# A change to a kernel

A Trainium2 kernel in raw Bass. Each change is traced through the code before it is run; then its result is given, and at the end why.

## The inputs

From the reference program:

~~~python
D_MODEL = 1024
BATCH = 1
SEQ = 512
DEPTH = 1
GRID_W = 64
ATT_HEADS = 8
ATT_KV_HEADS = 2
ATT_HEAD_DIM = 64
ATT_WIDTH = ATT_HEADS * ATT_HEAD_DIM
ATT_KV_WIDTH = ATT_KV_HEADS * ATT_HEAD_DIM
Q_BLOCK = 128
ROPE_THETA = 10000.0
HG_HEADS = 4
HG_DK = 128
HG_DV = 128
HG_WIDTH_K = HG_HEADS * HG_DK
HG_WIDTH_V = HG_HEADS * HG_DV
HG_CHUNK = 64
N_BRANCH = 2
IN_SPLITS = (ATT_WIDTH, ATT_KV_WIDTH, ATT_KV_WIDTH,
             HG_WIDTH_K, HG_WIDTH_K, HG_WIDTH_K, HG_WIDTH_V, HG_WIDTH_V,
             N_BRANCH * D_MODEL)
IN_WIDTH = sum(IN_SPLITS)
PEER_HEADS = 8
PEER_NKEYS = 128
PEER_N_EXPERTS = PEER_NKEYS * PEER_NKEYS
PEER_DKEY = 256
PEER_TOPK = 16
PEER_TOKEN_BLOCK = 128
PLE_DIM = 256
EPS = 1e-6
DEPTH_2 = 2
MIX_A = D_MODEL // 2
RET_HEADS = 4
RET_HEAD_DIM = (D_MODEL - MIX_A) // RET_HEADS
RET_WIDTH = RET_HEADS * RET_HEAD_DIM
IN_COLS = 2 * MIX_A + 4 * RET_WIDTH
CONV_WIDTH = 31
RET_CHUNK = 128
ROPE_BASE = 10000.0
S5_GROUP = 16
S5_STATE = 64
def setup_inputs(seed=0):
    out = dict(first_inputs(seed))
    for name, value in second_inputs(seed + 1).items():
        if name != "x":
            out[name + "_2"] = value
    return out
def setup_inputs(seed=0):
    import zlib
    import numpy as np
    out = dict(_drawn_inputs(seed))
    spreads = {}
    factors = {'norm_mix': 3.305,
     'q_norm': 8.0,
     'k_norm': 8.0,
     'hg_lb_raw': 6.599,
     'hg_out_norm': 11.364,
     'norm_ffn': 20.522,
     'norm_ple': 200.0,
     'conv_b_2': 8.0,
     'cln_g_2': 48.471,
     'cln_b_2': 200.0,
     's5_lam_re_2': 200.0,
     'norm_g_2': 4.999,
     'ada_b_2': 3.746,
     's5_lam_im_2': 64.0,
     's5_log_step_2': 64.0,
     's5_b_re_2': 64.0,
     's5_b_im_2': 64.0,
     's5_c_re_2': 64.0,
     's5_c_im_2': 64.0,
     's5_d_2': 3.492,
     'w_glu_a_2': 3.038,
     'w_glu_b_2': 8.0}
    for name, (base, spread) in spreads.items():
        noise = np.random.default_rng([zlib.crc32(name.encode()), seed]).standard_normal(out[name].shape)
        drawn = base * np.exp(spread * noise) if base else spread * noise
        out[name] = jnp.asarray(drawn.astype(out[name].dtype))
    for name, factor in factors.items():
        out[name] = (out[name] * factor).astype(out[name].dtype)
    return out
~~~

## The kernel

This version passes the check below. Parts that the changes do not touch are left out, as marked.

~~~python
from contextlib import ExitStack
import numpy as np
import concourse.bass as bass
from concourse import mybir
F32 = mybir.dt.float32
U32 = mybir.dt.uint32
ALU = mybir.AluOpType
ACT = mybir.ActivationFunctionType
AX = mybir.AxisListType
P = 128
S = 512
D = 1024
KT = D // P
TT = S // P
EPS = 1e-6
LN_EXP = "natural_log_exp_and_others"
AH, AKV, AD = 8, 2, 64
GH, GD = 4, 128
GC, GB = 64, 16
NCH, NBL = S // GC, GC // GB
PH, PK, PN, PX = 8, 16, 128, 128 * 128
# ... lines 22 to 25 left out
SG, SC, SP = 64, 16, 64
ST = 8
# ... lines 28 to 121 left out
        self.nc, self.dram, self.stages, self.spent = nc, dram, 0, []
    def const(self, name):
        at, n = CONST_AT[name]
        return self.dram["consts"][:, at:at + n]
    def col(self, name, at=0, n=None):
        a, k = COL_AT[name]
        return self.cols[:, a + at:a + at + (k - at if n is None else n)]
class Stage:
# ... lines 130 to 132 left out
        self.sems, self.core = [], core
# ... lines 134 to 143 left out
    def sb(self, name, shape, dt=F32):
        return self.ctx.enter_context(self.nc.sbuf_tensor(name + self.tag, shape, dt))
    def ps(self, name, shape):
        return self.ctx.enter_context(self.nc.psum_tensor(name + self.tag, shape, F32))
    def sem(self, name):
        self.sems.append(self.nc.alloc_semaphore(name + self.tag))
# ... lines 150 to 156 left out
class Norm:
    def __init__(self, core, st, gain, sq, ms, landed, name="norm", rstd=None):
        self.core, self.gain, self.sq, self.ms, self.landed = core, gain, sq, ms, landed
# ... lines 160 to 162 left out
    def scalar(self, act):
# ... lines 164 to 168 left out
        inverse_root(act, self.rstd, self.ms, D, self.core.eps[:, 0:1], self.logged, 0).then_inc(self.rooted, 1)
# ... lines 170 to 183 left out
class Sums:
    def __init__(self, core, st, ms, sq=None, some=slice(0, S)):
        self.core, self.ms, self.order, self.some = core, ms, range(KT), some
        self.sq = st.sb("sums_sq", [P, 2, S]) if sq is None else sq
        self.squared, self.summed, self.logged = (st.sem(x) for x in ("sums_squared", "sums_summed", "sums_logged"))
    def square(self, act, k):
        if k >= 2:
            act.wait_ge(self.summed, k - 1)
        act.activation(self.sq[:, k % 2, self.some], self.core.xT[:, self.order[k], self.some], ACT.Square).then_inc(self.squared, 1)
    def add(self, pe, k):
        pe.wait_ge(self.squared, k + 1)
        pe.matmul(self.ms, self.core.mats["ones"][:, :], self.sq[:, k % 2, self.some], start=(k == 0), stop=(k == KT - 1)).then_inc(self.summed, 1)
# ... lines 196 to 199 left out
    def __init__(self, core, st, gain, bias=None, out=None):
        self.core, self.gain, self.bias, self.out = core, gain, bias, core.hT if out is None else out
# ... lines 202 to 215 left out
def fetch_first(core, sp, rows):
    core.firsts += 1
    sp.dma_start(core.first[:, :], rows).then_inc(core.first_landed, 16)
class Feed:
    def __init__(self, core, st, made, through, chunks, following):
        self.core, self.made, self.through, self.chunks, self.following = core, made, through, chunks, following
        self.ring = st.sb("ring", [P, 2, 2048])
        self.landed = [st.sem("w_landed0"), st.sem("w_landed1")]
        self.first = core.firsts
    def load(self, sp):
        for c in range(1, len(self.chunks)):
            if c >= 3:
                sp.wait_ge(self.made, self.through[c - 2])
            sp.dma_start(self.ring[:, (c - 1) % 2, :], self.chunks[c]).then_inc(self.landed[(c - 1) % 2], 16)
# ... lines 230 to 232 left out
    def chunk(self, pe, c, wait):
        if c == 0:
            if wait:
                pe.wait_ge(self.core.first_landed, 16 * self.first)
# ... lines 237 to 240 left out
def block_of(core, name, i):
    return core.dram[name][i * P:(i + 1) * P, :]
class Views:
    def __init__(self, whole):
        self.whole, self.at = whole, 0
    def __call__(self, *shape):
        n = int(np.prod(shape))
        flat = self.whole[:, self.at:self.at + n]
        self.at += n
        if len(shape) == 1:
            return flat
        names = "abcde"[:len(shape)]
        return flat.rearrange(f"p ({' '.join(names)}) -> p {' '.join(names)}", **dict(zip(names, shape)))
# ... lines 254 to 256 left out
def chunk_of(n):
# ... lines 258 to 261 left out
    first, job = (0, 0) if n < JOB_UA else (19, JOB_GATE1) if n < JOB_UH else (25, JOB_OUT)
    return first + (n - job) // 2, (n - job) % 2
def first_mixer(core, following):
    dram = core.dram
    n = 2 * GH
    W = NCH * NBL
    with Stage(core) as st:
# ... lines 269 to 277 stand in the diff
        reset = st.sb("reset", [P, 2, S])
        causal = st.sb("causal", [P, 2, GC])
        c_row = st.sb("c_row", [P, D])
        work = st.sb("work", [P, 12064])
        ada = mg[:, KT:2 * KT, :].rearrange("p (s x) c -> p s (x c)", x=2)
        cut = Views(work)
# ... lines 284 to 289 left out
        cut = Views(work)
# ... lines 291 to 297 left out
        at = sqh.rearrange("p (d t c) -> p d t c", d=2, t=TT)
# ... lines 299 to 309 left out
        w_landed, last_landed = [st.sem(f"w_landed{s}") for s in range(2)], st.sem("last_landed")
        last_chunk = kf[:, :, :, :].rearrange("p d h s -> p (d h s)")[:, 0:2048]
        ada_landed = [st.sem(f"ada_landed{s}") for s in range(4)]
        (tables, c_landed, c_silu, multiplied, made, taken, added, merged, lb_step, lb_max, lb_exp) = (st.sem(x) for x in (
# ... lines 314 to 316 left out
        (scored, unit_step, maxed, expd, scaled, transposed, copied, mixed, out_done) = (st.sem(x) for x in (
# ... lines 318 to 323 left out
        ident, ones = core.mats["ident"], core.mats["ones"]
# ... lines 325 to 328 left out
        def _(sp):
# ... lines 330 to 332 left out
            sp.dma_start(core.cols[:, :], dram["cols"][:, :]).then_inc(cols_landed, 16)
# ... lines 334 to 337 left out
            sp.dma_start(ring[1][:, :], chunks[1]).then_inc(w_landed[1], 16)
            sp.dma_start(cs[:, 0, :], core.const("cos_att")).then_inc(tables, 16)
            sp.dma_start(cs[:, 1, :], core.const("sin_att")).then_inc(tables, 16)
            sp.dma_start(reset[:, :, :], core.const("reset").rearrange("p (d s) -> p d s", d=2)).then_inc(tables, 16)
            sp.dma_start(causal[:, :, :], core.const("causal").rearrange("p (d t c) -> p d t c", d=2, t=TT)[:, :, 0, :]).then_inc(tables, 16)
            for c in range(2, 28):
                sp.wait_ge(made, last_job[c - 2] + 1)
# ... lines 345 to 350 stand in the diff
        def _(pool):
            w = dram["ada_w"]
            pool.dma_start(c_row[:, :], dram["c_row"][:, :].partition_broadcast(P)).then_inc(c_landed, 16)
            pool.wait_ge(x_landed[KT // 2 - 1], 16)
            for m in range(N_ADA):
                if m >= 4:
                    pool.wait_ge(multiplied, m - 3)
                pool.dma_start(ada[:, m % 4, :], w[m // 2 * P:(m // 2 + 1) * P, m % 2 * D:(m % 2 + 1) * D]).then_inc(ada_landed[m % 4], 16)
        def place(u):
# ... lines 360 to 368 left out
        def _(pe):
# ... lines 370 to 376 left out
            def job(x):
# ... lines 378 to 380 left out
                elif j == 0:
                    pe.wait_ge(w_landed[c % 2], 16 * ((c + 1) // 2))
# ... lines 383 to 437 left out
            def transposes(u):
                pe.wait_ge(scaled, u + 1)
                if u >= 2:
                    pe.wait_ge(copied, u - 1)
# ... lines 442 to 444 left out
            def mix(j):
                pe.wait_ge(copied, 8 * j + 8)
# ... lines 447 to 473 left out
            def turn_keys(h):
                pe.wait_ge(k_ready, 2 * h + 1)
                if h == 0:
                    pe.wait_ge(copied, 32)
# ... lines 478 to 483 left out
            def score(h):
                pe.wait_ge(k_ready, 2 * h + 2)
                if h:
                    pe.wait_ge(o_logged, h)
                for d in range(2):
                    for n_ in range(NCH // 2 * NBL * 2):
                        c, i = n_ // (2 * NBL) * 2 + n_ % 2, n_ // 2 % NBL
                        r_ = GC * (c % 2)
                        last = pe.matmul(pa[r_:r_ + GC, d, c // 2, GB * i:GB * (i + 1)], kk[:, d, c, i, :],
                                         qd[:, d, c * GC + GB * i:c * GC + GB * (i + 1)], start=True, stop=True,
                                         skip_group_check=True)
                last.then_inc(a_scores, 1)
# ... lines 496 to 510 left out
            def inside(h):
# ... lines 512 to 516 left out
                for t in range(TT):
                    pe.matmul(po[:, t * P:(t + 1) * P], hv[:, t, h * P:(h + 1) * P], atb[:, t, :], start=(t == 0), stop=False,
                              skip_group_check=True)
            def across(h, lo, hi):
# ... lines 521 to 526 left out
                if hi == NCH:
                    last.then_inc(o_done, 1)
# ... lines 529 to 552 left out
            pe.wait_ge(y_ready, GH)
# ... lines 554 to 562 left out
        def _(act):
# ... lines 564 to 566 left out
            def take_square(x, i):
                take(x, sq[:, i, :], ACT.Square).then_inc(squared, 1)
                act.activation(qk[:, i, :], acc[:, x % 2, :], ACT.Copy).then_inc(taken, 1)
# ... lines 570 to 587 left out
            act.activation(v, bank[:, 5, :].rearrange("p (t c) -> p t c", t=TT), ACT.Copy).then_inc(v_ready, 1)
# ... lines 589 to 591 left out
            for i in range(n):
                take(JOB_F + i, kf[:, i // GH, i % GH, :], ACT.Sigmoid).then_inc(taken, 1)
            for h in range(GH):
                take(JOB_HQ + h, hq[:, h, :], ACT.Silu).then_inc(taken, 1)
            def copy(u):
# ... lines 597 to 600 left out
                act.activation(probT[:, :, a, t * P:(t + 1) * P], bank[:, 2 + u % 2, :].rearrange("p (b q) -> p b q", b=TT),
                               ACT.Copy).then_inc(copied, 1)
            def out(x):
                j, a = divmod(x, 2)
                act.wait_ge(mixed, j + 1)
                act.activation(ya[64 * a:64 * a + 64, j, :], bank[64 * a:64 * a + 64, 4 + a, :], ACT.Copy).then_inc(out_done, 1)
            def take_later(x):
                if x < JOB_G:
                    half, pair = divmod(x - JOB_HV, 2)
                    act.wait_ge(made, x + 1)
                    act.activation(hv[:, 2 * pair:2 * pair + 2, half * 256:(half + 1) * 256],
                                   acc[:, x % 2, :].rearrange("p (t c) -> p t c", t=2), ACT.Copy).then_inc(taken, 1)
# ... lines 613 to 665 left out
            def root_out(h):
                act.wait_ge(o_done, h + 1)
                act.activation(sqh, po, ACT.Square).then_inc(o_squared, 1)
            def invert_out(h):
                act.wait_ge(o_summed, h + 1)
                act.activation(rstd, pn, ACT.Ln, scale=1.0 / GD, bias=core.eps[:, 0:1]).then_inc(o_logged, 1)
# ... lines 672 to 709 left out
        def _(dve):
# ... lines 711 to 750 left out
            dve.wait_ge(tables, 64)
# ... lines 752 to 758 left out
            def forget(i):
                d, h = divmod(i, GH)
                dve.wait_ge(taken, JOB_F + i + 1)
                dve.tensor_scalar(lf[:, d, h, :], kf[:, d, h, :], r[:, 5, i:i + 1], r[:, 4, i:i + 1], ALU.mult, ALU.add).then_inc(forgot, 1)
                dve.wait_ge(forgot, i + 1)
                dve.tensor_scalar(kf[:, d, h, :], lf[:, d, h, :], -1.0, 1.0, ALU.mult, ALU.add).then_inc(kept, 1)
# ... lines 765 to 817 left out
            def gates_two(h):
# ... lines 819 to 822 left out
                dve.tensor_tensor(kd[:, :, :], kd[:, :, :], kf[:, :, h, :], ALU.mult).then_inc(k_ready, 1)
# ... lines 824 to 831 left out
            def mask(h):
                dve.wait_ge(a_scores, h + 1)
                if h:
                    dve.wait_ge(o_done, h)
# ... lines 836 to 841 left out
            def states(h, lo, hi):
                dve.wait_ge(kv_made, 2 * h + (1 if lo == 0 else 2))
                for x in range(lo, hi):
                    for d in range(2):
                        c, _ = chunk(d, x)
                        if x == 0:
                            if h:
                                dve.wait_ge(o_done, h)
# ... lines 850 to 924 left out
QUAD, TOK = 4, 32
RING, EARLY = 9, 8
DONE = 3 * P
def sequence():
    first = [[(0, 0), (0, 1), (0, 2), (0, 3)], [(0, 4), (0, 5), (1, 0), (1, 1)], [(0, 6), (0, 7), (1, 2), (1, 3)],
             [(0, 8), (0, 9), (1, 4), (1, 5)]]
    first += [[(0, 10 + i), (1, 6 + i), (2, i), (3, i)] for i in range(6)]
    first += [[(1, 12), (2, 6), (2, 7), (3, 6)], [(1, 13), (2, 8), (3, 7), (3, 8)], [(1, 14), (2, 9), (2, 10), (3, 9)],
              [(1, 15), (2, 11), (3, 10), (3, 11)], [(2, 12), (2, 13), (3, 12), (3, 13)], [(2, 14), (2, 15), (3, 14), (3, 15)]]
    out = [[(0, j, s) for j, s in group] for group in first]
    for su in range(1, len(SUPERS)):
        out += [[(su, j, s) for j in range(QUAD)] for s in range(PK)]
    return out[:-1] + [out[-1][0:2], out[-1][2:3], out[-1][3:4]]
def pick_times():
    counts = {-1: 8, 0: 4, 1: 4}
    counts.update({3 + i: 1 + i % 2 for i in range(11)})
    todo = [(u, part) for u in range(QUAD * len(SUPERS)) for part in range(4)]
    times, g = {}, -1
    while todo:
        n = counts.get(g, 1 if g >= 14 else 0)
        times[g], todo = todo[:n], todo[n:]
        g += 1
    return times
def slots(groups):
    queue, found, filled = [(s, None) for s in range(EARLY)], [], [0] * RING
    for g, group in enumerate(groups):
        if g == PK:
            queue = [(s, -1) for s in range(EARLY, RING)] + queue
# ... lines 953 to 967 left out
def peer(core, following):
    groups, times = sequence(), pick_times()
    slot = slots(groups)
    at_group = {what: g for g, parts in times.items() for what in parts}
    starts = [sum(len(x) for x in groups[:g]) for g in range(len(groups))]
# ... lines 973 to 980 stand in the diff
        v, ixf = st.sb("v", [P, 2, PK]), st.sb("ixf", [P, 2, PK])
        ix = st.sb("ix", [P, 2, PK], U32)
        hit = st.sb("hit", [P, 2, PK, PK])
        cand, left = hit[:, 0, :, :], hit[:, 1, :, :]
        best = st.sb("best", [P, PK])
        pos = st.sb("pos", [P, PK], U32)
        part = st.sb("part", [P, 2, PK], U32)
        partf, name = st.sb("partf", [P, 2, PK]), st.sb("name", [P, 2, PK])
        ex = st.sb("ex", [P, PK])
# ... lines 990 to 996 stand in the diff
        pt = st.ps("pt", [P, S])
        ps = st.ps("ps", [P, 2, PN])
# ... lines 999 to 1005 stand in the diff
        w_proj = core.hT[:, 0:4, :].rearrange("p k s -> p (k s)")
        pT = core.hT[:, 4:6, :]
        proj_landed, gate_landed, rooted, lift_normed, lift_made, lift_taken, lifted, lift_step = (st.sem(n) for n in (
# ... lines 1009 to 1011 left out
        w_landed = [st.sem(f"w_landed{s}") for s in range(4)]
        pair_landed = [st.sem(f"pair_landed{s}") for s in range(RING)]
        (tables, made, taken, transposed, copied, scored, sc_ready, keyed, v_step, picked, summing, expd, dotted, gelu_done, wt_ready,
         diag_ready, used, tile_out, back, added, normed, first_made, first_taken, squared, summed, logged, spread_set) = (st.sem(n) for n in (
             "tables", "made", "taken", "transposed", "copied", "scored", "sc_ready", "keyed", "v_step", "picked", "summing", "expd",
             "dotted", "gelu_done", "wt_ready", "diag_ready", "used", "tile_out", "back", "added",
             "normed", "first_made", "first_taken", "squared", "summed", "logged", "spread_set"))
        block = st.block()
# ... lines 1020 to 1027 stand in the diff
        next_at = late + PK
        def y(t, k):
# ... lines 1030 to 1046 stand in the diff
            sp.dma_start(w_proj, block_of(core, "w_ple", 1)).then_inc(proj_landed, 16)
            sp.dma_start(pT, core.dram["pT"].rearrange("p (k s) -> p k s", k=2)).then_inc(proj_landed, 16)
            for c in range(1, KT // 2):
                sp.wait_ge(lift_made, 4 * c - 1)
                sp.dma_start(core.first[:, :], block_of(core, "w_ple", c + 1)).then_inc(gate_landed, 16)
# ... lines 1052 to 1054 left out
        def _(pool):
            chosen = 0
            for n, (su, j, s) in enumerate(x for group in groups for x in group):
                if QUAD * su + j + 1 > chosen:
                    chosen = QUAD * su + j + 1
                    pool.wait_ge(picked, chosen)
                at, before, _ = slot[n]
                if before == -1:
                    pool.wait_ge(made, 2 * PH)
# ... lines 1064 to 1070 stand in the diff
        def _(pe):
            def project_first(i):
# ... lines 1073 to 1079 stand in the diff
                    last = pe.matmul(acc[:, i // 4, i % 4 * P:(i % 4 + 1) * P], ring[i // 2][:, k * 256 + i % 2 * P:k * 256 + (i % 2 + 1) * P],
                                     core.hT[:, k, 0:P], start=(k == 0), stop=(k == KT - 1), skip_group_check=True)
                if i % 4 == 3:
                    last.then_inc(first_made, 1)
            def project_rest(i):
                if i < 2:
                    pe.wait_ge(first_taken, i + 1)
                else:
                    pe.wait_ge(taken, i - 1)
                for k in range(KT):
                    if i == 0:
                        pe.wait_ge(normed, KT + k + 1)
                    last = pe.matmul(acc[:, i % 2, P:S], ring[i // 2][:, k * 256 + i % 2 * P:k * 256 + (i % 2 + 1) * P], core.hT[:, k, P:S],
                                     start=(k == 0), stop=(k == KT - 1))
                last.then_inc(made, 1)
# ... lines 1095 to 1101 stand in the diff
                                     core.hT[:, k, :], start=(k == 0), stop=(k == KT - 1))
                last.then_inc(made, 1)
            def score(u):
                t, g = SUPERS[u // QUAD]
                if u < QUAD:
                    pe.wait_ge(first_taken, 2)
                else:
                    pe.wait_ge(taken, 8 * g + 8)
                if u:
                    pe.wait_ge(sc_ready, u)
                for q in range(2):
                    for hh in range(QUAD):
                        i, some = 2 * (QUAD * g + hh) + q, slice(t * P + u % QUAD * TOK, t * P + (u % QUAD + 1) * TOK)
# ... lines 1115 to 1131 stand in the diff
                for n in range(2):
                    pe.wait_ge(tile_out, 2 * t + n + 1)
                    if t:
                        pe.wait_ge(added, 2 * t - 1 + n)
                    for k in range(4):
                        last = pe.transpose(acc[:, n, k * P:(k + 1) * P], y(t, 4 * n + k), ident[:, :])
# ... lines 1138 to 1169 left out
            def last_sums():
                for n in range(2):
                    pe.wait_ge(squared, 3 + n)
                    for k in range(4 * n, 4 * n + 4):
                        last = pe.matmul(pt[:, DONE:], core.mats["ones"][:, :], plain[:, k * P:(k + 1) * P],
                                         start=(k == 0), stop=(k == KT - 1))
# ... lines 1176 to 1188 stand in the diff
            for g, group in enumerate(groups):
                for i, (su, j, s) in enumerate(group):
                    t = SUPERS[su][0]
                    if t >= 2 and (t, j) not in begun:
                        pe.wait_ge(tile_out, 2 * t - 2)
                pe.wait_ge(diag_ready, starts[g] + len(group))
                for half in range(2):
                    for i, (su, j, s) in enumerate(group):
# ... lines 1197 to 1216 stand in the diff
                    sums_done()
                if g in lift_at:
                    gate(lift_at[g])
# ... lines 1220 to 1227 left out
        def _(act):
            def take_first(b):
                act.wait_ge(first_made, b + 1)
                act.activation(qT[:, 4 * b:4 * b + 4, 0:P], acc[:, b, :].rearrange("p (i s) -> p i s", i=4), ACT.Copy).then_inc(first_taken, 1)
            def take_rest(i):
                act.wait_ge(made, i + 1)
                act.activation(qT[:, i, P:S], acc[:, i % 2, P:S], ACT.Copy).then_inc(taken, 1)
            def project(i):
                act.wait_ge(made, i + 1)
                act.activation(qT[:, i, :], acc[:, i % 2, :], ACT.Copy).then_inc(taken, 1)
            def score(u):
                act.wait_ge(scored, u + 1)
# ... lines 1240 to 1249 stand in the diff
            def out(t, g):
                act.wait_ge(used, g)
                for half in range(2):
                    act.activation(qT[:, KT + 4 * half:KT + 4 * half + 4, t * P:(t + 1) * P],
                                   po[:, t % 2, half * 512:(half + 1) * 512].rearrange("p (k s) -> p k s", k=4), ACT.Copy).then_inc(tile_out, 1)
# ... lines 1255 to 1257 left out
            def lift(n):
# ... lines 1259 to 1261 left out
                act.activation(shut(n), acc[:, 0, 0:DONE], ACT.Sigmoid).then_inc(lift_taken, 1)
                act.wait_ge(lift_made, 2 * n + 2)
                act.activation(qT[:, n, :], acc[:, 1, :], ACT.Copy).then_inc(lift_taken, 1)
# ... lines 1265 to 1280 stand in the diff
                size = len(group)
                act.wait_ge(dotted, starts[g] + size)
                act.activation(ge[:, g % 4, 0:size], a[:, g % 4, 0:size], ACT.Gelu_apprx_tanh).then_inc(gelu_done, 1)
                act.wait_ge(wt_ready, g + 1)
                if g >= 3:
# ... lines 1286 to 1304 stand in the diff
                    act.wait_ge(added, 6)
                    squares(squared)
                if g == late + 4:
                    act.preload_act_table_set(LN_EXP)
                    act.wait_ge(summed, 1)
                    inverse_root(act, core.rstd[:, 0:DONE], pt[:, 0:DONE], D, core.eps[:, 0:1], logged, 0).then_inc(rooted, 1)
# ... lines 1311 to 1315 left out
                if g == next_at + 2:
                    act.preload_act_table_set(LN_EXP)
                    act.wait_ge(next_summed, 1)
                    inverse_root(act, core.rstd[:, 0:DONE], pt[:, 0:DONE], D, core.eps[:, 0:1], logged, 1).then_inc(next_rooted, 1)
# ... lines 1320 to 1328 left out
        def _(dve):
# ... lines 1330 to 1383 left out
            def lift(n):
                e, x = shut(n), core.xT[:, n, 0:DONE]
                dve.wait_ge(lift_taken, 2 * n + 2)
                dve.tensor_tensor(e, e, qT[:, n, 0:DONE], ALU.mult).then_inc(lift_step, 1)
# ... lines 1388 to 1394 left out
            for some in (slice(0, P), slice(P, S)):
                for k in range(KT):
                    dve.scalar_tensor_tensor(core.hT[:, k, some], core.xT[:, k, some], gain[:, k:k + 1], core.rstd[:, some],
                                             ALU.mult, ALU.mult).then_inc(normed, 1)
# ... lines 1399 to 1405 stand in the diff
                for i, (su, j, s) in enumerate(group):
                    t = SUPERS[su][0]
                    at, _, filled = slot[starts[g] + i]
# ... lines 1409 to 1415 stand in the diff
                su = group[0][0]
                some = weight[:, su % 2, :, :].rearrange("p s j -> p (s j)")
                done, lots = 0, runs([QUAD * s + j for _, j, s in group])
# ... lines 1419 to 1433 left out
def ple(core):
    with Stage(core) as st:
        H = S - DONE
        some = slice(DONE, S)
# ... lines 1438 to 1477 left out
        def _(dve):
# ... lines 1479 to 1482 left out
            for j in range(KT):
                dve.wait_ge(taken, j + 1)
                dve.tensor_tensor(gate[:, j, :], gate[:, j, :], proj[:, j, some], ALU.mult).then_inc(gated, 1)
                dve.wait_ge(gated, j + 1)
                dve.tensor_tensor(core.xT[:, j, some], core.xT[:, j, some], gate[:, j, :], ALU.add).then_inc(added, 1)
# ... lines 1488 to 1491 left out
        self.core, self.feed, self.made = core, feed, made
# ... lines 1493 to 1513 left out
LOW, HIGH = slice(0, S // 2), slice(S // 2, S)
def quarter(pe, out, weight, tokens, start):
    for k in range(4):
        last = pe.matmul(out, weight(k), tokens(k), start=(start and k == 0), stop=(k == 3), skip_group_check=True)
    return last
class Pairs:
# ... lines 1520 to 1522 left out
        self.px, self.py = st.sb("px", [P, 2, S // 2]), st.sb("py", [P, 2, S // 2])
# ... lines 1524 to 1529 left out
    def first(self, pe, ready=None):
# ... lines 1531 to 1559 left out
    def copies(self, act, p):
# ... lines 1561 to 1564 left out
        act.activation(self.px[:, :, :], two(self.x(p)), ACT.Copy).then_inc(self.x_copied, 1)
        act.wait_ge(self.y_made, p)
        act.activation(self.py[:, :, :], two(self.y(p)), ACT.Copy).then_inc(self.y_copied, 1)
# ... lines 1568 to 1591 left out
def feed_forward_halves(core, layer, following):
    N1, HT = FF // P, FF // P // 2
    with Stage(core) as st:
# ... lines 1595 to 1597 left out
        cut = Views(th[:, :, :, :].rearrange("p i k s -> p (i k s)"))
# ... lines 1599 to 1608 left out
        pairs = Pairs(core, st, feed, made, bank, core.hT, th, u1, v1)
        halves, px, py, x_made, y_made, x_copied, y_copied = (
            pairs.halves, pairs.px, pairs.py, pairs.x_made, pairs.y_made, pairs.x_copied, pairs.y_copied)
# ... lines 1612 to 1616 left out
        def _(pe):
# ... lines 1618 to 1621 left out
            for j in range(4):
# ... lines 1623 to 1625 left out
                for kk in range(4):
# ... lines 1627 to 1641 left out
                    first = quarter(pe, x[:, HIGH], halves.sum(n, 2), lambda k: t[:, 1, at + k, :], False)
                    if kk == 3:
                        first.then_inc(x_made, 1)
# ... lines 1645 to 1665 left out
        def _(act):
            def copy(dst, src, done):
                act.activation(dst, src, ACT.Copy).then_inc(done, 1)
# ... lines 1669 to 1751 left out
        pairs = Pairs(core, st, feed, made, bank, core.hT, th, u[:, :], v[:, :])
# ... lines 1753 to 1841 left out
        pairs = Pairs(core, st, feed, made, bank, core.hT, th, u[:, :], v[:, :])
# ... lines 1843 to 1897 left out
def second_mixer0(core, following):
    pad = CW // 2
    d = core.dram
    with Stage(core) as st:
# ... lines 1902 to 1935 left out
        def _(pe):
# ... lines 1937 to 1962 left out
            def score(u):
                h, m = divmod(u, TT)
                if u < 2:
                    pe.wait_ge(turn_free, 7 + u)
                else:
                    pe.wait_ge(weighted, u - 1)
                if m == 0:
                    pe.wait_ge(roped, 2 * h + 2)
                pe.matmul(pr[:, u % 2, :], qk[:, 2 * h + 1, m * P:(m + 1) * P], qk[:, 2 * h, :],
                          start=True, stop=True).then_inc(turned, 1)
# ... lines 1973 to 2058 left out
        def _(act):
# ... lines 2060 to 2062 left out
            def take_tokens(n):
                half, pair = divmod(n - 16, 2)
# ... lines 2065 to 2200 left out
def s5_tables(core, st, place, part):
    N = SG
    dram = core.dram
# ... lines 2204 to 2222 left out
        at, n = TABLE[name]
# ... lines 2224 to 2355 left out
        for name, power, with_, first, second in (("tp", pb, b, ALU.add, ALU.subtract), ("w2", pc, cc, ALU.subtract, ALU.add)):
# ... lines 2357 to 2365 left out
def s5(core):
    with Stage(core) as st:
# ... lines 2368 to 2388 left out
        ident = core.mats["ident"]
        half = [slice(0, SP), slice(SP, P)]
# ... lines 2391 to 2410 left out
        def _(pe):
# ... lines 2412 to 2459 left out
            def outputs_states(i):
                pe.wait_ge(h_ready, 2 * i + 2)
                for d in range(2):
                    for ri in range(2):
                        for q in range(2):
                            for par in range(2):
                                last = pe.matmul(bank[half[par], 6 + par, q * P:(q + 1) * P], hs[half[par], i % 2, d, ri, q, d:d + SN],
                                                 w2(i, half[par])[:, ri, 2 * d + q, :], start=False, stop=(d == 1 and ri == 1),
                                                 skip_group_check=True)
# ... lines 2469 to 2521 left out
        def _(act):
            def ends_weights(i):
                for ri in range(2):
# ... lines 2525 to 2527 left out
                    act.activation(w1[:, i % 2, ri, :, :], bank[:, ri, :].rearrange("p (g x) -> p g x", g=4), ACT.Copy).then_inc(w1_copied, 1)
            def own_taps(i):
# ... lines 2530 to 2532 left out
                for par in range(2):
                    act.activation(taps[half[par], i % 2, :], bank[half[par], 2 + par, 0:(2 * ST - 1) * SC], ACT.Copy).then_inc(taps_copied, 1)
            def own_weights(i, part):
# ... lines 2536 to 2540 left out
                act.activation(dst, src, ACT.Copy).then_inc(dm_copied, 1)
# ... lines 2542 to 2547 left out
            for n in range(8):
# ... lines 2549 to 2551 left out
                act.activation(dst, bank[:, 6 + n % 2, :].rearrange("p (t g c) -> p t g c", t=4, g=8), ACT.Copy).then_inc(put_copied, 1)
# ... lines 2553 to 2565 left out
            for n in range(0, 8, 2):
                for par in range(2):
                    dst, src = rows_back(n, par)
                    act.wait_ge(back, n + 1)
                    act.activation(dst, src, ACT.Copy).then_inc(back_copied[0], 1)
        @block.vector
        def _(dve):
# ... lines 2573 to 2599 left out
            def add(i):
                dve.wait_ge(y_done, i + 1)
                for par in range(2):
                    here = h2[half[par], 2 * i:2 * i + 2, :]
                    dve.tensor_tensor(here, bank[half[par], 6 + par, 0:2 * P].rearrange("p (g x) -> p g x", g=2), here, ALU.add).then_inc(z_done, 1)
# ... lines 2605 to 2610 left out
            for kk in range(4):
                skip = h2[:, 8 * kk:8 * kk + 8, :].rearrange("p g (t c) -> p g t c", c=SC)
                row = drow[:, kk * P:(kk + 1) * P].rearrange("p (g c) -> p g c", c=SC).unsqueeze(2).to_broadcast([P, 8, ST, SC])
# ... lines 2614 to 2650 left out
    pairs = [x[:, j * P:(j + 1) * P] for j in range(4) for x in (val, gate)]
# ... lines 2652 to 2665 left out
def build(nc, dram, out):
    core = Core(nc, dram)
    with ExitStack() as ctx:
        def sb(name, shape):
            return ctx.enter_context(nc.sbuf_tensor(name, shape, F32))
        core.xT = sb("xT", [P, KT, S])
        core.hT = sb("hT", [P, KT, S])
        core.cols = sb("cols", [P, N_COLS])
        core.mats = {n: sb(n, [P, P]) for n in ("ident", "ones", "ones64", "rot_att")}
        core.eps = sb("eps", [P, 1])
        core.rstd = sb("rstd", [P, S])
        core.first = sb("first", [P, 2048])
# ... lines 2678 to 2687 stand in the diff
        glu_halves(core, block_of(core, "w_fc1_1", 0))
        feed_forward_halves(core, 1, None)
        final_norm(core, out)
# ... lines 2691 to 2700 left out
def lay_out(a):
# ... lines 2702 to 2706 left out
    pair = np.arange(AH).reshape(2, 4).T.reshape(-1)
    tile = lambda w, i: w[:, i * P:(i + 1) * P]
    q, k, v = part[0].reshape(D, AH, AD)[:, pair].reshape(D, -1), part[1], part[2]
    early = [k, tile(q, 0), tile(q, 1), v, tile(q, 2), tile(q, 3), part[4], part[5], part[3], part[6], part[7]]
# ... lines 2711 to 2730 left out
def kernel(**inputs):
# ... lines 2732 to 2735 left out
    dram = {n: nc.dram_tensor("in_" + n, v.shape, F32, kind="ExternalInput").ap() for n, v in arrays.items()}
# ... lines 2737 to 2741 left out
~~~

## The check

Each version is built for the chip and then run in the instruction-level simulator with its race detector on. The run must end, and the outputs must be finite and agree with the reference within bounds. A version can fail by a data race, a semaphore race, a deadlock, NaN or inf, wrong values, a read of memory that it has not written, or a refusal by the build. The simulator fills memory that was never written with NaN and refuses most reads of bytes that still belong to an earlier tile. The race detector takes semaphore waits and drains, with what follows from them, as order. Queue order serves between TensorE's matmuls and transposes, except in the row-tile case below; on another engine it does not order a compute instruction's write after an earlier compute instruction's read, whatever the distance. It also counts as data races, when nothing orders them, two engines on one PSUM bank and 32-partition quadrant, reads included; two matmuls from different row tiles of one tiling mode into one bank and quadrant; and two Pool instructions in which different Q7 cores both read or both write the same 16 partitions, the cores being counted from each operand's start partition. A wait on an engine's compute instruction covers its earlier compute instructions. Most reads of SBUF or PSUM bytes last written under another tensor's name are refused, padding included.

## Change 1, to the kernel above

~~~diff
--- before.py
+++ after.py
@@ -269,9 +269,8 @@
         other = st.sb("other", [P, KT * 256])
         ring = [core.first, other]
         hq, hg = st.sb("hq", [P, GH, S]), st.sb("hg", [P, GH, S])
-        kf, lf = st.sb("kf", [P, 2, GH, S]), st.sb("lf", [P, 2, GH, S])
-        hv = st.sb("hv", [P, TT, GH * GD])
-        ya = st.sb("ya", [P, 4, S])
+        cut = Views(core.shared)
+        kf, lf, hv, ya = cut(2, GH, S), cut(2, GH, S), cut(TT, GH * GD), cut(4, S)
         mg = st.sb("mg", [P, 2 * KT, S])
         r = st.sb("r", [P, 6, n])
         stat = st.sb("stat", [P, 3, 8])
@@ -345,6 +344,11 @@
                 sp.dma_start(ring[c % 2][:, :], chunks[c]).then_inc(w_landed[c % 2], 16)
             sp.wait_ge(k_ready, 2 * GH)
             sp.dma_start(last_chunk, chunks[28]).then_inc(last_landed, 16)
+            sp.wait_ge(o_done, GH)
+            for c in range(1, 3):
+                sp.dma_start(core.shared[:, 4096 + 2048 * (c - 1):4096 + 2048 * c], block_of(core, "w_peer", c)).then_inc(core.peer_landed[c], 16)
+            sp.dma_start(core.shared[:, 10240:12288], block_of(core, "w_peer", 3)).then_inc(core.peer_landed[3], 16)
+            sp.dma_start(core.shared[:, 8192:10240], dram["sub_keys"][:, :]).then_inc(core.peer_landed[0], 16)
             sp.wait_ge(made, last_job[26] + 1)
             fetch_first(core, sp, following)
         @block.gpsimd
@@ -973,8 +977,9 @@
     units = QUAD * len(SUPERS)
     with Stage(core) as st:
         qT = core.qT
-        keys = st.sb("keys", [P, 2 * PH, PN])
-        h_rows = st.sb("h_rows", [P, 2, QUAD, D])
+        cut = Views(core.shared)
+        h_rows, keys = cut(2, QUAD, D), cut(2 * PH, PN)
+        pair_last = cut(2 * D)
         iota = st.sb("iota", [P, PK])
         spread = st.sb("spread", [P, TOK])
         sc, rest = st.sb("sc", [P, 2, 2, PN]), st.sb("rest", [P, 2, PN])
@@ -990,7 +995,8 @@
         tot = st.sb("tot", [P, 2])
         idx = st.sb("idx", [P, 2, QUAD, PK], U32)
         weight = st.sb("weight", [P, 2, PK, QUAD])
-        pair = st.sb("pair", [P, RING, 2 * D])
+        pairs = st.sb("pair", [P, EARLY, 2 * D])
+        place = [pairs[:, s, :] for s in range(EARLY)] + [pair_last]
         diag = st.sb("diag", [P, 3, QUAD, TOK])
         a, ge, wt = (st.sb(n, [P, 4, QUAD]) for n in ("a", "ge", "wt"))
         acc = st.ps("acc", [P, 2, S])
@@ -999,7 +1005,7 @@
         po = st.ps("po", [P, 2, D])
         gain = core.col("norm_ffn")
         early = h_rows[:, 1, :, :].rearrange("p j d -> p (j d)")
-        ring = [core.first[:, :], early[:, 0:2048], early[:, 2048:4096], pair[:, EARLY, :]]
+        ring = [core.first[:, :], early[:, 0:2048], early[:, 2048:4096], pair_last]
         held = [0, 1, 2, 3, 0, 3, 0, 3]
         plain = h_rows[:, 0, :, :].rearrange("p j d -> p (j d)")
         hp = plain[:, 0:KT * DONE].rearrange("p (k s) -> p k s", k=KT)
@@ -1020,8 +1026,8 @@
         ident = core.mats["ident"]
         w = core.dram["w_peer"]
         late = 2 * PK * 3
-        project_at = {g: 8 + g - 4 for g in range(4, 12)}
-        tokens_at = {start + 2 * j: (t, j) for t, start in ((1, 6), (2, 3 * PK + 2), (3, 4 * PK + 2)) for j in range(QUAD)}
+        project_at = {g: 8 + g - 3 for g in range(3, 11)}
+        tokens_at = {start + n: 2 * QUAD * t + n for t, start in ((1, 5), (2, 3 * PK + 3), (3, 4 * PK + 3)) for n in range(2 * QUAD)}
         out_at = {3 * PK: 0, 4 * PK: 1, late: 2}
         back_at = {3 * PK + 2: 0, 4 * PK + 2: 1, late + 1: 2}
         lift_at = {late + 6 + n: n for n in range(KT)}
@@ -1030,17 +1036,15 @@
             return qT[:, KT + k, t * P:(t + 1) * P]
         def shut(n):
             return plain[:, KT * DONE + n % 2 * DONE:KT * DONE + (n % 2 + 1) * DONE]
-        def score_after(g):
-            return [u for u in range(units) if at_group[u, 0] == g + 1 and u >= QUAD]
+        rest_at = {0: (3, 4), 1: (5, 6), 2: (7,)}
+        def scored_at(g):
+            return [u for u in range(QUAD, units) if at_group[u, 0] == g + 2]
         @block.sync
         def _(sp):
-            sp.dma_start(keys[:, :, :], core.dram["sub_keys"].rearrange("p (h n) -> p h n", n=PN)).then_inc(tables, 16)
             sp.dma_start(iota[:, :], core.const("iota16")).then_inc(tables, 16)
-            for c in range(1, 4):
-                sp.dma_start(ring[c], w[c * P:(c + 1) * P, :]).then_inc(w_landed[c], 16)
             for c, free in ((4, 2), (5, 8), (6, 10), (7, 12)):
                 sp.wait_ge(made, free)
-                sp.dma_start(ring[held[c]], w[c * P:(c + 1) * P, :]).then_inc(w_landed[held[c]], 16)
+                sp.dma_start(ring[held[c]], w[c * P:(c + 1) * P, :]).then_inc(w_landed[c - 4], 16)
             sp.wait_ge(made, 2 * PH)
             sp.dma_start(core.first[:, :], block_of(core, "w_ple", 0)).then_inc(gate_landed, 16)
             sp.wait_ge(copied, 2 * QUAD * TT)
@@ -1064,7 +1068,7 @@
                 elif before is not None:
                     pool.wait_ge(used, before + 1)
                 pool.indirect_dma_start(
-                    out=pair[:, at, :], out_offset=None, in_=core.dram["peer_uv"][:, :],
+                    out=place[at], out_offset=None, in_=core.dram["peer_uv"][:, :],
                     in_offset=bass.IndirectOffsetOnAxis(ap=idx[:, su % 2, j, s:s + 1], axis=0),
                 ).then_inc(pair_landed[at], 16)
         @block.tensor
@@ -1073,7 +1077,7 @@
                 if i == 0:
                     pe.wait_ge(core.first_landed, 16 * fetched)
                 elif i % 2 == 0:
-                    pe.wait_ge(w_landed[i // 2], 16)
+                    pe.wait_ge(core.peer_landed[i // 2], 16)
                 for k in range(KT):
                     if i == 0:
                         pe.wait_ge(normed, k + 1)
@@ -1095,7 +1099,7 @@
             def project(i):
                 c = i // 2
                 if i % 2 == 0:
-                    pe.wait_ge(w_landed[held[c]], 16 * (held[:c + 1].count(held[c]) - (held[c] == 0)))
+                    pe.wait_ge(w_landed[c - 4], 16)
                 pe.wait_ge(taken, i - 1)
                 for k in range(KT):
                     last = pe.matmul(acc[:, i % 2, :], ring[held[c]][:, k * 256 + i % 2 * P:k * 256 + (i % 2 + 1) * P],
@@ -1115,17 +1119,16 @@
                         last = pe.matmul(ps[hh * TOK:(hh + 1) * TOK, q, :], qT[:, i, some], keys[:, i, :], start=True, stop=True,
                                          skip_group_check=True)
                 last.then_inc(scored, 1)
-            def tokens(t, j):
-                for half in range(2):
-                    n = 2 * (QUAD * t + j) + half
-                    if n:
-                        pe.wait_ge(copied, n)
-                    for k in range(4):
-                        some = core.hT[:, half * 4 + k, t * P + j * TOK:t * P + (j + 1) * TOK]
-                        for hh in range(QUAD):
-                            last = pe.matmul(pt[hh * TOK:(hh + 1) * TOK, k * P:(k + 1) * P], some, ident[:, :], start=True, stop=True,
-                                             skip_group_check=True)
-                    last.then_inc(transposed, 1)
+            def tokens(n):
+                u, half = divmod(n, 2)
+                if n:
+                    pe.wait_ge(copied, n)
+                for k in range(4):
+                    some = core.hT[:, half * 4 + k, u * TOK:(u + 1) * TOK]
+                    for hh in range(QUAD):
+                        last = pe.matmul(pt[hh * TOK:(hh + 1) * TOK, k * P:(k + 1) * P], some, ident[:, :], start=True, stop=True,
+                                         skip_group_check=True)
+                last.then_inc(transposed, 1)
             def turn_back(t):
                 if t == 0:
                     pe.wait_ge(taken, 2 * PH)
@@ -1176,13 +1179,17 @@
                 last.then_inc(summed, 1)
             for i in range(8):
                 project_first(i)
-            pe.wait_ge(tables, 32)
+            pe.wait_ge(core.peer_landed[0], 16)
             score(0)
-            for j in range(QUAD):
-                tokens(0, j)
+            tokens(0)
+            tokens(1)
+            tokens(2)
+            tokens(3)
             score(1)
+            for n in range(4, 2 * QUAD):
+                tokens(n)
             score(2)
-            for i in range(4):
+            for i in range(3):
                 project_rest(i)
             score(3)
             begun = set()
@@ -1197,20 +1204,19 @@
                         t, quad = SUPERS[su]
                         at = slot[starts[g] + i][0]
                         last = pe.matmul(po[j * TOK:(j + 1) * TOK, t % 2, half * 512:(half + 1) * 512], diag[:, g % 3, i, :],
-                                         pair[:, at, D + half * 512:D + (half + 1) * 512],
+                                         place[at][:, D + half * 512:D + (half + 1) * 512],
                                          start=((t, j, half) not in begun), stop=(quad == 1 and s == PK - 1), skip_group_check=True)
                         begun.add((t, j, half))
                         begun.add((t, j))
                 last.then_inc(used, 1)
-                if g in (0, 1):
-                    project_rest(4 + 2 * g)
-                    project_rest(5 + 2 * g)
+                for u in scored_at(g):
+                    score(u)
+                if g in tokens_at:
+                    tokens(tokens_at[g])
+                for i in rest_at.get(g, ()):
+                    project_rest(i)
                 if g in project_at:
                     project(project_at[g])
-                for u in score_after(g):
-                    score(u)
-                if g in tokens_at:
-                    tokens(*tokens_at[g])
                 if g in back_at:
                     turn_back(back_at[g])
                 if g == late + 3:
@@ -1240,10 +1246,10 @@
                 if u >= 2:
                     act.wait_ge(keyed, u - 1)
                 act.activation(sc[:, u % 2, :, :], ps[:, :, :], ACT.Copy).then_inc(sc_ready, 1)
-            def tokens(t, j):
-                for half in range(2):
-                    act.wait_ge(transposed, 2 * (QUAD * t + j) + half + 1)
-                    act.activation(h_rows[:, t % 2, j, half * 512:(half + 1) * 512], pt[:, :], ACT.Copy).then_inc(copied, 1)
+            def tokens(n):
+                u, half = divmod(n, 2)
+                act.wait_ge(transposed, n + 1)
+                act.activation(h_rows[:, u // QUAD % 2, u % QUAD, half * 512:(half + 1) * 512], pt[:, :], ACT.Copy).then_inc(copied, 1)
             def exponentials(u):
                 act.wait_ge(summing, u + 1)
                 act.activation(ex[:, :], ex[:, :], ACT.Exp, accum_out=tot[:, 0:1]).then_inc(expd, 1)
@@ -1265,16 +1271,16 @@
             take_first(0)
             take_first(1)
             score(0)
-            for j in range(QUAD):
-                tokens(0, j)
+            for n in range(4):
+                tokens(n)
             score(1)
             exponentials(0)
+            for n in range(4, 2 * QUAD):
+                tokens(n)
             score(2)
             take_rest(0)
+            exponentials(1)
             take_rest(1)
-            exponentials(1)
-            take_rest(2)
-            take_rest(3)
             score(3)
             act.wait_ge(spread_set, 1)
             for g, group in enumerate(groups):
@@ -1286,19 +1292,19 @@
                     act.wait_ge(used, g - 2)
                 for i in range(size):
                     act.activation(diag[:, g % 3, i, :], spread[:, :], ACT.Copy, scale=wt[:, g % 4, i:i + 1]).then_inc(diag_ready, 1)
-                if g in (0, 1):
-                    exponentials(2 + g)
-                    take_rest(4 + 2 * g)
-                    take_rest(5 + 2 * g)
-                if g in project_at:
-                    project(project_at[g])
-                for u in score_after(g):
+                for u in scored_at(g - 1):
                     score(u)
                 for u, part_ in times.get(g, []):
-                    if part_ == 2 and u >= QUAD:
+                    if part_ == 3:
                         exponentials(u)
-                if g in tokens_at:
-                    tokens(*tokens_at[g])
+                if g == 0:
+                    take_rest(2)
+                for i in rest_at.get(g - 1, ()):
+                    take_rest(i)
+                if g - 1 in project_at:
+                    project(project_at[g - 1])
+                if g - 1 in tokens_at:
+                    tokens(tokens_at[g - 1])
                 if g in out_at:
                     out(out_at[g], g)
                 if g == late + 2:
@@ -1399,7 +1405,7 @@
             step(dve.tensor_tensor(spread[:, :], ident[:, 0:TOK], ident[:, TOK:2 * TOK], ALU.add))
             step(dve.tensor_tensor(spread[:, :], spread[:, :], ident[:, 2 * TOK:3 * TOK], ALU.add))
             dve.tensor_tensor(spread[:, :], spread[:, :], ident[:, 3 * TOK:], ALU.add).then_inc(spread_set, 1)
-            dve.wait_ge(tables, 32)
+            dve.wait_ge(tables, 16)
             for what in times[-1]:
                 pick(*what)
             for g, group in enumerate(groups):
@@ -1409,7 +1415,7 @@
                     if su == 0 or s == 0:
                         dve.wait_ge(copied, 2 * (QUAD * t + j) + 2)
                     dve.wait_ge(pair_landed[at], 16 * filled)
-                    row = pair[:, at, 0:D]
+                    row = place[at][:, 0:D]
                     dve.scalar_tensor_tensor(row, row, 1.0, h_rows[:, t % 2, j, :], ALU.mult, ALU.mult,
                                              accum_out=a[:, g % 4, i:i + 1]).then_inc(dotted, 1)
                 dve.wait_ge(gelu_done, g + 1)
@@ -2678,10 +2684,12 @@
         core.scratch = nc.dram_tensor("s5_tables", (ROUNDS * P, N_TABLE), F32).ap()
         core.first_landed, core.firsts = nc.alloc_semaphore("first_landed"), 0
         core.mod, core.gain = sb("mod", [P, 12 * KT]), sb("gain", [P, 4 * KT])
-        first_mixer(core, block_of(core, "w_peer", 0))
-        with nc.sbuf_tensor("qT", [P, 2 * PH, S], F32) as core.qT:
-            peer(core, block_of(core, "w_ple", 0))
-            ple(core)
+        core.peer_landed = [nc.alloc_semaphore(f"peer_landed{i}") for i in range(4)]
+        with nc.sbuf_tensor("shared", [P, 12288], F32) as core.shared:
+            first_mixer(core, block_of(core, "w_peer", 0))
+            with nc.sbuf_tensor("qT", [P, 2 * PH, S], F32) as core.qT:
+                peer(core, block_of(core, "w_ple", 0))
+                ple(core)
         second_mixer0(core, block_of(core, "w_fc1_0", 0))
         feed_forward_first(core, 0, block_of(core, "w_glu", 0), s5_tables)
         s5(core)
~~~

### Trace

1. The hunks in order.
 - `first_mixer`: `kf`, `lf`, `hv`, `ya` become views of `core.shared`.
 - Sync queue of `first_mixer`: new wait on `o_done`, then four prefetch DMAs with `core.peer_landed[0..3]`.
 - `peer` allocation: `h_rows`, `keys`, `pair_last` are views of `core.shared`. `pair` keeps 8 slots, reached through `place`.
 - Schedules: `project_at` becomes 3..10, `tokens_at` holds one half per group, `rest_at` is new, and `score_after` (g+1) becomes `scored_at` (g+2).
 - Peer sync queue: the key load and the loads of chunks 1..3 go. Chunks 4..7 use `w_landed[c - 4]`.
 - Pool: the gather writes `place[at]`.
 - PE: waits on `peer_landed`, `tokens(n)` per half, and a new order after `used`: score, tokens, rest, project.
 - ACT: the same schedule one group later, with `exponentials` moved to part 3.
 - DVE: `tables` threshold 32 to 16, and `place[at]`.
 - `build`: allocates `peer_landed` and `shared` (12288 floats).

2. Layout of `shared`. In the mixer `kf` is 0..4096, `lf` 4096..8192, `hv` 8192..10240, `ya` 10240..12288. In `peer`, `h_rows` is 2*4*1024 = 8192 floats at 0, `keys` 16*128 = 2048 at 8192, `pair_last` 2048 at 10240. The total is 12288, as allocated. `early` is `h_rows[:, 1]`, 4096..8192. The prefetch puts chunk 1 at 4096, chunk 2 at 6144, chunk 3 at 10240 and the keys at 8192. `ring[1]`, `ring[2]`, `ring[3]` and `keys` name exactly those ranges, all under the tensor name `shared`. Space in `peer` is unchanged: 8192 + 2048 + one 2048 slot were separate before.

3. Does the prefetch overwrite live mixer data? It follows `sp.wait_ge(o_done, GH)`. `o_done` rises on the last matmul of `across`, and a wait on a PE instruction covers its earlier ones, so the `hv` reads in `inside(h)` are covered. `last_chunk` is in 0..2048 and is not touched. The matmuls that read `ya`, and any late use of `lf`, lie in omitted lines. Nothing printed shows a read after the wait.

4. Peer weight loads. Chunk 4 goes to `ring[0]` after `made` 2, chunk 5 to `ring[3]` after 8, chunk 6 to `ring[0]` after 10, chunk 7 to `ring[3]` after 12. `made` 8 means rests 0..7, so chunk 3's last reader is finished. The increments are one 16 each on `w_landed[0..3]`, and `project` waits for 16 on `w_landed[c - 4]`, so the counts agree. The keys' only printed reader is PE `score`, after `peer_landed[0]`. `tables` now carries only `iota`, which matches 16.

5. Token halves. n = 8 at g = 5, n = 15 at g = 12, then 16..23 at 51..58 and 24..31 at 67..74. With the first eight this makes 32 copies, the count sync waits for. For n = 9, u = 4 and half = 1, the source columns are 128..160 and the target is `h_rows[:, 1, 0, 512:1024]`, which is correct. Could that copy land on chunks 1 or 2 still being read? It waits for `transposed`, issued by PE behind every rest projection in program order, so that closes if PE gets there.

6. Does PE get there? The pick schedule by hand: `counts` is 8 at -1, 4 at 0, 4 at 1, nothing at 2 (`1 if g >= 14 else 0`), then 1 at 3, 2 at 4, and so on. `times[-1]` takes units 0 and 1, `times[0]` unit 2, `times[1]` unit 3, `times[2]` is empty, and `times[3]` is [(4, 0)]. Thus `at_group[4, 0]` = 3. Unit 5 has part 0 at g = 6, unit 6 at 8, unit 7 at 11.

7. `scored_at(g)` selects `at_group[u, 0] == g + 2`. At g = 0 it is empty, since no unit from 4 up starts at 2. At g = 1 it is [4]. The PE body there runs `for u in scored_at(g): score(u)` first and `for i in rest_at.get(g, ())` afterwards.

8. What does `score(4)` wait for? u = 4 is not below QUAD, so it takes `pe.wait_ge(taken, 8 * g + 8)` with the inner g from `SUPERS[1]`. That table is not printed, but its g is a head group, 0 or 1, so the threshold is 8 or 16. The least is 8.

9. How high can `taken` be then? Its increments come from `take_rest` and `project` on ACT, each after `made` i+1. PE has issued rests 0, 1, 2 before the loop and 3, 4 at g = 0 (`rest_at[0]` = (3, 4)). Rests 5 and 6 stand behind `score(4)` in the same iteration, rest 7 is at g = 2, and the first `project` is at g = 3. So `made` stops at 5, and `taken` can reach 5 at most. `first_taken` is another semaphore and does not help.

10. Could another queue raise it? ACT's `take_rest(5)` needs `made` 6, which only PE supplies. PE sits at its wait for `taken` 8 and never issues rest 5. The old code issued rests 4, 5 at g = 0 and 6, 7 at g = 1, and scored unit 4 at g = 2 (`g + 1` = 3), so its wait was met. The moved score and the spread rests together close a cycle: PE waits for `taken` 8, `taken` for `made` 8, `made` for PE.

11. Remaining places. ACT at iteration g copies what PE made at g-1, so `tokens(n+1)` at PE g+1 needs `copied` from ACT g+1, which needs only PE's earlier work. Exponentials at part 3 depend on where DVE waits for `expd`, in omitted lines. For unit 8, `times` gives part 2 at g = 16 and part 3 at g = 17; a DVE wait inside part 2 would also stall, but that is not shown.

12. Weighing: the wait of step 8 cannot be met on any schedule, early in the peer stage. A race over `ya` or `lf` in the mixer would be met sooner, but it rests on unseen lines and no printed line supports it. The space, view shapes and weight counts hold. The forecast is that the run stops with PE at `score(4)` in group 1, waiting for `taken` to pass 5.

Verdict before the run: it deadlocks (chance of passing: 3 in 100).

### Result

The version deadlocked.

~~~text
DeadlockException: Deadlock detected!
simulate(): machine quiescent with 13 timeline(s) still parked — deadlock:
  Core 0: PE waits for ACT, ACT waits for PE.
  Core 0: PE is stuck at I-5676 (EventSemaphore, just before kernel.py:1119): taken_2 (Sem206) is 5 and must be >= 8. ACT I-7871 (Activation, kernel.py:1240) would add 1, but comes 2 instructions after I-7868, where ACT is stuck; 10 more instructions would add to it.
  Core 0: ACT is stuck at I-7868 (EventSemaphore, just before kernel.py:1248): scored_2 (Sem209) is 4 and must be >= 5. PE I-5684 (Matmult, kernel.py:1119) would add 1, but comes 8 instructions after I-5676, where PE is stuck; 27 more instructions would add to it.
  Core 0: SP is stuck at I-3259 (DMACopy, kernel.py:1
~~~

## Why change 1 failed

Another version passed the same check. Against the failing version:

~~~diff
--- before.py
+++ after.py
@@ -940,12 +940,12 @@
         out += [[(su, j, s) for j in range(QUAD)] for s in range(PK)]
     return out[:-1] + [out[-1][0:2], out[-1][2:3], out[-1][3:4]]
 def pick_times():
-    counts = {-1: 8, 0: 4, 1: 4}
-    counts.update({3 + i: 1 + i % 2 for i in range(11)})
+    counts = {-1: 8, 0: 4, 1: 4, 15: 2}
+    counts.update({5 + i: n for i, n in enumerate((2, 2, 2, 1, 2, 1, 2, 1, 2, 1))})
     todo = [(u, part) for u in range(QUAD * len(SUPERS)) for part in range(4)]
     times, g = {}, -1
     while todo:
-        n = counts.get(g, 1 if g >= 14 else 0)
+        n = counts.get(g, 1 if g >= PK else 0)
         times[g], todo = todo[:n], todo[n:]
         g += 1
     return times
~~~

The message names the cycle. The old `counts` put unit 4's part 0 at group 3. Since `scored_at` selects `at_group[u, 0] == g + 2`, PE calls `score(4)` at g = 1, ahead of `for i in rest_at.get(g, ()): project_rest(i)`. Its `pe.wait_ge(taken, 8 * g + 8)` has threshold 8, as the message prints. Only rests 0..4 have been issued by then (0, 1, 2 before the loop, 3, 4 at g = 0), so `taken` stops at 5. ACT takes rests 3 and 4 at g = 1, then parks in its own `score(4)` at g = 2, with `scored` 4 of 5, ahead of `take_rest(5)`.

Before the change, rests 4..7 were issued by g = 1 and `score_after` reached unit 4 only at g = 2.

The repair starts part 0 at group 5, so `score(4)` falls at g = 3. Rest 7 is issued at g = 2 and taken by ACT at g = 3, ahead of its `score(4)` at g = 4, so `taken` reaches 8. That cures the cycle.

The deciding rule comes from the code: each in-order queue waits for an increment that stands behind the other's wait. The Trainium skill's hang guide gives unsatisfiable semaphore waits as a usual cause of hangs, so a chip would stall too; not run.

The trace in hindsight. The forecast was right. Steps 6 to 10 decided it: `at_group[4, 0]` = 3, `score(4)` at g = 1, `taken` at most 5, threshold at least 8. The message confirms 5 and 8. Step 8 rested on the unprinted `SUPERS`; the message fixes the threshold at 8. Step 3 left reads of `ya` and `lf` open and step 11 left the DVE wait for `expd` open. The repair leaves the prefetch and the part 3 exponentials as they were, and that version passes, so the simulator found no fault in either there. Unit 8 still has part 2 at group 16 and part 3 at 17.

To carry over. When a change moves one call a group earlier and spreads its producers over later groups, tabulate per group the highest count each queue can have issued before the wait and compare it with the threshold, including the order of calls inside the group.
